# A change to a kernel

A Trainium2 kernel in raw Bass. Each change is traced through the code before it is run; then its result is given, and at the end why.

## The inputs

From the reference program:

~~~python
D_MODEL = 1024
BATCH = 1
SEQ = 256
DEPTH = 2
HEAD_DIM = 64
A_HEADS = 8
A_KV_RANK = 128
IDX_HEADS = 4
IDX_DIM = 64
IDX_TOPK_MAX = 256
B_HEADS = 8
C_HEADS = 16
MOBA_BLOCK = 256
MOBA_TOPK = 3
Q_BLOCK = 128
D_FF = -(-8 * D_MODEL // (3 * 256)) * 256
DEEPNORM_ALPHA = (2 * DEPTH) ** 0.25
DEEPNORM_BETA = (8 * DEPTH) ** -0.25
EVEN_IN = A_HEADS * HEAD_DIM + A_KV_RANK + IDX_HEADS * IDX_DIM + IDX_DIM + IDX_HEADS + 3 * B_HEADS * HEAD_DIM
ODD_IN = 3 * C_HEADS * HEAD_DIM
NEG = -1e30
kernel_name = "hybrid_dsa_stickbreak_moba_deepnorm"
_drawn_inputs = setup_inputs
def setup_inputs(seed: int = 0) -> dict:
    key = jax.random.key(seed)
    ks = jax.random.split(key, 16)
    n_even = (DEPTH + 1) // 2
    n_odd = DEPTH // 2
    f32 = jnp.float32
    nrm = lambda k, shp, s: jax.random.normal(k, shp, f32) * s
    return {
        "x": jax.random.normal(ks[0], (BATCH, SEQ, D_MODEL), f32),
        "even_w_in": nrm(ks[1], (n_even, D_MODEL, EVEN_IN), D_MODEL ** -0.5),
        "even_kv_norm": 1.0 + nrm(ks[2], (n_even, A_KV_RANK), 0.05),
        "even_w_uk": nrm(ks[3], (n_even, A_HEADS, HEAD_DIM, A_KV_RANK), A_KV_RANK ** -0.5),
        "even_w_uv": nrm(ks[4], (n_even, A_HEADS, A_KV_RANK, HEAD_DIM), A_KV_RANK ** -0.5),
        "even_w_out": nrm(ks[5], (n_even, D_MODEL, D_MODEL), D_MODEL ** -0.5 * DEEPNORM_BETA),
        "odd_w_in": nrm(ks[6], (n_odd, D_MODEL, ODD_IN), D_MODEL ** -0.5),
        "odd_w_out": nrm(ks[7], (n_odd, D_MODEL, D_MODEL), D_MODEL ** -0.5 * DEEPNORM_BETA),
        "ln_mix_g": 1.0 + nrm(ks[8], (DEPTH, D_MODEL), 0.05),
        "ln_mix_b": nrm(ks[9], (DEPTH, D_MODEL), 0.02),
        "ffn_gate": nrm(ks[10], (DEPTH, D_MODEL, D_FF), D_MODEL ** -0.5),
        "ffn_up": nrm(ks[11], (DEPTH, D_MODEL, D_FF), D_MODEL ** -0.5),
        "ffn_down": nrm(ks[12], (DEPTH, D_FF, D_MODEL), D_FF ** -0.5 * DEEPNORM_BETA),
        "ln_ffn_g": 1.0 + nrm(ks[13], (DEPTH, D_MODEL), 0.05),
        "ln_ffn_b": nrm(ks[14], (DEPTH, D_MODEL), 0.02),
    }
def setup_inputs(seed=0):
    import zlib
    import numpy as np
    out = dict(_drawn_inputs(seed))
    spreads = {}
    factors = {'even_kv_norm': 8.0}
    for name, (base, spread) in spreads.items():
        noise = np.random.default_rng([zlib.crc32(name.encode()), seed]).standard_normal(out[name].shape)
        drawn = base * np.exp(spread * noise) if base else spread * noise
        out[name] = __import__('jax').numpy.asarray(drawn.astype(out[name].dtype))
    for name, factor in factors.items():
        out[name] = (out[name] * factor).astype(out[name].dtype)
    return out
~~~

## The kernel

This version passes the check below. Parts that the changes do not touch are left out, as marked.

~~~python
from contextlib import ExitStack
import concourse.bass as bass
from concourse import mybir
F32 = mybir.dt.float32
F32R = mybir.dt.float32r
ALU = mybir.AluOpType
ACT = mybir.ActivationFunctionType
AX_X = mybir.AxisListType.X
P = 128
D = 1024
S = 256
KT = D // P
DH = 64
A_HEADS, B_HEADS, C_HEADS, I_HEADS = 8, 8, 16, 4
# ... lines 15 to 28 left out
L1_WHAT = (("v", 1), ("v", 0), ("q", 0), ("k", 0), ("q", 1), ("k", 1), ("q", 2), ("k", 2), ("v", 2), ("q", 3), ("k", 3),
# ... lines 30 to 39 left out
def build(nc, x, xT, stream, w_uk, w_uv, kv_norm, ln_rows, consts, out):
    with ExitStack() as ctx:
# ... lines 42 to 51 left out
        oThi = sb("oThi", [P, KT, S], F32R)
        oTlo = sb("oTlo", [P, KT, S], F32R)
        ahi, alo = oThi, oTlo
# ... lines 55 to 70 left out
        bank = [ctx.enter_context(nc.psum_tensor(f"bank{b}", [P, 512], F32)) for b in range(8)]
# ... lines 72 to 83 left out
        FIRST = [slice(i * CW // 2, (i + 1) * CW // 2) for i in range(2)]
        QUARTER = [slice(i * CW // 4, (i + 1) * CW // 4) for i in range(4)]
# ... lines 86 to 109 left out
        proj_evac = sem("proj_evac")
# ... lines 111 to 121 left out
        scores_done, logits_done, max_done, probs_ready = (
            sem("scores_done"), sem("logits_done"), sem("max_done"), sem("probs_ready"))
        probT_done, probT_ready, pv_done = sem("probT_done"), sem("probT_ready"), sem("pv_done")
        rinv_ready, pnorm_ready, oThi_ready, oTlo_ready = (
            sem("rinv_ready"), sem("pnorm_ready"), sem("oThi_ready"), sem("oTlo_ready"))
        z_done, absz_ready, e_ready, l_ready, sp_ready, sp_masked, rem_done, a_exp, a_masked = (
            sem("z_done"), sem("absz_ready"), sem("e_ready"), sem("l_ready"), sem("sp_ready"), sem("sp_masked"),
            sem("rem_done"), sem("a_exp"), sem("a_masked"))
        acc_done, res_done, stat_done, mv_ready, lnv_ready, rstd_ready, norm_ready = (
            sem("acc_done"), sem("res_done"), sem("stat_done"), sem("mv_ready"), sem("lnv_ready"),
            sem("rstd_ready"), sem("norm_ready"))
        tr0_done, tr1_done, scaled = sem("tr0_done"), sem("tr1_done"), sem("scaled")
        gate_done, silu_ready, amul_ready, ahi_ready, alo_ready = (
            sem("gate_done"), sem("silu_ready"), sem("amul_ready"), sem("ahi_ready"), sem("alo_ready"))
        glo_ready, ulo_ready, gsum_ready, usum_ready = (
            sem("glo_ready"), sem("ulo_ready"), sem("gsum_ready"), sem("usum_ready"))
        stored, rows_done = sem("stored"), sem("rows_done")
        block = ctx.enter_context(nc.Block())
        SLOTS0 = 18
        FILL0 = [(4 + s // 2, s % 2) for s in range(12)] + [(10, 0), (11, 0), (10, 1), (11, 1), (12, 0), (12, 1)]
        Z_AT, R_AT, BV_AT = {0: 0, 5: 1, 8: 2, 11: 3}, {2: 0, 7: 1, 10: 2, 13: 3}, {5: 0, 10: 1, 12: 2, 15: 3}
        S_AT, T_AT, AV_AT = {5: 0, 8: 1, 11: 2, 13: 3}, {8: 0, 11: 1, 13: 2, 15: 3}, {10: 0, 12: 1, 15: 2, 16: 3}
        EARLY = (0, 5, 11)
# ... lines 145 to 154 stand in the diff
            for kind, at in (("B", BV_AT), ("A", AV_AT)):
                if s in at:
                    PV[kind, at[s]] = len(PV)
        for j in range(C_PAIRS):
            PV["C", j] = len(PV)
        SOFT_PV = [PV["A", j] for j in range(A_PAIRS)] + [PV["C", j] for j in range(C_PAIRS)]
        LOOPS = (PAIRS - 3) // 2
        WARM = 11
        FF_SLOT = [t % 4 for t in range(FT - 2)] + [4, 5]
        TR_BANK = (4, 0, 4)
        def o_place(kind, j):
            if kind == "C":
                return bank[3], j % 2, j
            if kind == "A":
                return (bank[6], 0, j) if j < 2 else (bank[3], j - 2, j)
            return bank[1 if j == 3 else 6], 1, 4 + j
# ... lines 171 to 179 stand in the diff
            return bank[t][:].rearrange("p (j g f) -> p j g f", j=2, g=2)
        def tile_bank(t):
            return 2 * ((t + 1) % 2)
        @block.sync
        def _(sp):
            half = (slice(0, HW), slice(HW, CW))
            sp.dma_start(first[:, FIRST[0]], stream[0][:, FIRST[0]]).then_inc(first_loaded[0], 16)
            for j in range(2):
                sp.dma_start(hT[:, 4 * j:4 * j + 4], xT[:, 4 * j:4 * j + 4]).then_inc(xT_loaded[j], 16)
            sp.dma_start(first[:, FIRST[1]], stream[0][:, FIRST[1]]).then_inc(first_loaded[1], 16)
            for c in range(1, L0_FFN):
                for j in range(2):
                    if c > RAW:
                        sp.wait_ge(wlo_ready, 2 * (c - RAW) + j - 1)
                    sp.dma_start(raw[:, c % RAW, half[j]], stream[ORDER[c]][:, half[j]]
                                 ).then_inc(raw_loaded[c % RAW][j], 16)
            def pairs_of_chunks(first, end):
                with sp.Fori(first // RAW, end // RAW) as i:
                    for s in range(RAW):
                        for j in range(2):
                            sp.wait_ge(wlo_ready, 2 * RAW * i + (2 * (s - RAW) + j - 1))
                            sp.dma_start(raw[:, s, half[j]], stream[RAW * i + s][:, half[j]]
                                         ).then_inc(raw_loaded[s][j], 16)
# ... lines 203 to 209 left out
            for t in range(2):
                for a in range(2):
                    cols = slice(a * 512, (a + 1) * 512)
# ... lines 213 to 216 left out
        def _(pool):
# ... lines 218 to 244 left out
            for n in range(4):
                if n % 2 == 0:
                    if n == 0:
                        pool.wait_ge(z_done, B_HEADS)
                    pool.wait_ge(scores_done, A_HEADS if n == 0 else A_HEADS + C_HEADS)
# ... lines 250 to 253 left out
                if n < 3:
                    for b in range(4):
                        part = (slice(None), slice(2 * b, 2 * b + 2), slice(0, P))
                        pool.wait_ge(hT0_ready, 4 * n + b + 1)
                        nc.gpsimd.tensor_tensor(hTlo[part], hT[part], hThi[part].bitcast(F32), ALU.subtract
                                                ).then_inc(hTlo0_ready, 1)
        @block.scalar
        def _(act):
            def split_hi_half(c, j, i=0):
                act.wait_ge(raw_loaded[c % RAW][j], 16 * (c // RAW + c % RAW) + 16 * (RING // RAW) * i)
                nc.scalar.copy(whi[:, c % RING, j * HW:(j + 1) * HW], raw[:, c % RAW, j * HW:(j + 1) * HW]
# ... lines 265 to 268 left out
                for j in range(2):
                    split_hi_half(c, j, i)
            def evac_proj(c, n, dst, scale=1.0):
                act.wait_ge(chunk_used, c + 1)
                nc.scalar.activation(dst, bank[4 + n % 2][:].rearrange("p (t c) -> p t c", t=2), ACT.Copy,
                                     scale=scale).then_inc(proj_evac, 1)
            def exp_rows(n):
                act.wait_ge(max_done, 2 * n + 2)
                p = prob[:, n % 4]
                if n >= 4:
                    act.wait_ge(rinv_ready, n // 2 - 1)
                nc.scalar.activation(p[:, 0:P], p[:, 0:P], ACT.Exp, bias=nmax[:, n % 4, 0:1],
                                     accum_out=rsum[:, n % 4, 0:1])
                nc.scalar.activation(p[:, P:TRI], p[:, P:TRI], ACT.Exp, bias=nmax[:, n % 4, 1:2],
                                     accum_out=rsum[:, n % 4, 1:2]).then_inc(probs_ready, 1)
            def evac_probT(n):
                act.wait_ge(probT_done, n + 1)
                if n >= 4:
                    act.wait_ge(pv_done, SOFT_PV[(n - 4) // 2] + 1)
                nc.scalar.copy(probT[:, n % 4], probT_bank(n)[:, 0:TRI]).then_inc(probT_ready, 1)
            def evac_oT_hi(kind, j):
                o, half, kt = o_place(kind, j)
                act.wait_ge(pv_done, PV[kind, j] + 1)
                nc.scalar.copy(oThi[:, kt, :], o[:, half * S:(half + 1) * S]).then_inc(oThi_ready, 1)
# ... lines 293 to 298 stand in the diff
                act.wait_ge(mv_ready, k + 1)
                nc.scalar.activation(lnv[:, t:t + 1], mv[:, t, 1:2], ACT.Ln, bias=eps[:, 0:1]).then_inc(lnv_ready, 1)
                act.wait_ge(lnv_ready, k + 1)
                nc.scalar.activation(rstd[:, t:t + 1], lnv[:, t:t + 1], ACT.Exp, scale=-0.5).then_inc(rstd_ready, 1)
            def norm(n):
                norm_rstd(n, 0)
                if n == 1:
                    split_hi(NORM_CHUNK[n] + AHEAD - 1)
                for b in range(4):
                    part = (slice(None), slice(2 * b, 2 * b + 2), slice(0, P))
                    turned = turned_pair(n, 0, b)
                    act.wait_ge(tr0_done, 2 * n + b // 2 + 1)
                    nc.scalar.copy(hThi[part], turned).then_inc(hThi0_ready, 1)
                    nc.scalar.copy(hT[part], turned).then_inc(hT0_ready, 1)
                norm_rstd(n, 1)
                split_hi(NORM_CHUNK[n] + AHEAD)
                for b in range(4):
                    act.wait_ge(tr1_done, 2 * n + b // 2 + 1)
                    nc.scalar.copy(hThi[:, 2 * b:2 * b + 2, P:S], turned_pair(n, 1, b)).then_inc(hThi_ready, 1)
            act.preload_act_table_set("natural_log_exp_and_others")
            def first_quarter(i):
                act.wait_ge(first_loaded[i // 2], 16)
                nc.scalar.copy(whi[:, 0, QUARTER[i]], first[:, QUARTER[i]]).then_inc(first_hi, 1)
            first_quarter(0)
            first_quarter(1)
            for b in range(4):
                act.wait_ge(xT_loaded[b // 2], 16)
                nc.scalar.copy(hThi[:, 2 * b:2 * b + 2], hT[:, 2 * b:2 * b + 2]).then_inc(hThi_ready, 1)
# ... lines 327 to 331 left out
            nc.scalar.copy(crawT, bank[4][:, S:2 * S])
            nc.scalar.copy(wT, bank[4][DH:DH + I_HEADS, 0:S])
            nc.scalar.copy(kiT[0:DH], bank[4][0:DH, 0:S])
            nc.scalar.copy(kiT[DH:P], bank[4][0:DH, 0:S]).then_inc(proj_evac, 1)
# ... lines 336 to 359 left out
            nc.scalar.copy(ukT, bank[6][:]).then_inc(ukT_ready, 1)
            act.wait_ge(ctr_done, 1)
            nc.scalar.copy(cT, bank[7][:, S:2 * S]).then_inc(cT_ready, 1)
            evac_proj(3, 3, kT[:, 0:2, :])
            act.wait_ge(kA_done, 1)
            for j in range(2):
                nc.scalar.copy(kT[:, 4 + 2 * j:6 + 2 * j, :], bank[6 + j][:].rearrange("p (k s) -> p k s", k=2)
                               ).then_inc(kA_ready, 1)
            split_hi_half(6, 0)
            def evac_l0(c):
# ... lines 370 to 372 left out
                elif c == 7:
# ... lines 374 to 394 left out
            def stick_exp(m):
                for n in (2 * m, 2 * m + 1):
                    act.wait_ge(rem_done, n + 1)
                    if n >= 2:
                        act.wait_ge(pv_done, PV["B", m - 1] + 1)
                    nc.scalar.activation(stick[:, n % 2, :], bank[n % 2][:, 0:TRI], ACT.Exp).then_inc(a_exp, 1)
            def dsa_exp(j):
                exp_rows(2 * j)
                exp_rows(2 * j + 1)
            def values_hi(s):
                if s in BOTH_AT:
                    evac_both_hi(s)
                elif s in BV_AT:
                    evac_oT_hi("B", BV_AT[s])
                if s in AV_AT and s not in BOTH_AT:
                    evac_oT_hi("A", AV_AT[s])
            for s in range(SLOTS0):
# ... lines 412 to 417 left out
                if s in T_AT:
                    evac_probT(2 * T_AT[s])
                    evac_probT(2 * T_AT[s] + 1)
# ... lines 421 to 431 left out
                elif s in S_AT:
                    dsa_exp(S_AT[s])
            def ffn_rows(L, base):
# ... lines 435 to 444 left out
                for t in range(2):
# ... lines 446 to 448 left out
                    nc.scalar.copy(ahi[:, t, :], bank[4 + t][:, 0:S]).then_inc(ahi_ready, 1)
            def ffn_tile(L, c, t, i=0, more=1, ahi_first=False):
# ... lines 451 to 453 left out
                nc.scalar.copy(gful[:, t % 2], bank[tile_bank(t)][:, S:2 * S]).then_inc(glo_ready, 1)
# ... lines 455 to 460 left out
                nc.scalar.copy(uful[:, t % 2], bank[tile_bank(t) + 1][:, S:2 * S]).then_inc(ulo_ready, 1)
                act.wait_ge(amul_ready, n + 1)
                nc.scalar.copy(ahi[:, FF_SLOT[t], :], aful[:, t % 2]).then_inc(ahi_ready, 1)
                if more and ahi_first:
                    split_hi(c + AHEAD, i)
            def ffn(L):
# ... lines 467 to 477 left out
                for at in range(3):
# ... lines 479 to 481 left out
                    elif more:
                        split_hi(c + at + AHEAD)
            split_hi(NORM_CHUNK[0] + AHEAD - 1)
            norm(0)
            act.preload_act_table_set("silu_and_others")
            ffn(0)
            act.preload_act_table_set("natural_log_exp_and_others")
            norm(1)
            def evac_l1(q):
                what, g = L1_WHAT[q]
                dst = {"q": qT[:, 2 * g:2 * g + 2, :], "k": kT[:, 2 * g:2 * g + 2, :], "v": v[:, :, g * S:(g + 1) * S]}
                if q == 2:
                    act.wait_ge(norm_ready, 8)
                evac_proj(L1_IN + q, 10 + q, dst[what], DH ** -0.5 if what == "q" else 1.0)
            for q in range(4):
                split_hi(L1_IN + q + AHEAD)
                if q < 2:
                    if q == 0:
                        act.wait_ge(rows_done, 2)
                    else:
                        act.wait_ge(chunk_used, L1_IN + 2)
                    nc.scalar.copy(v[:, q, 0:2 * S], bank[4 + q][:]).then_inc(proj_evac, 1)
                else:
                    evac_l1(q)
            for s in range(SLOTS1):
                q, half = FILL1[s]
# ... lines 508 to 522 stand in the diff
            act.preload_act_table_set("natural_log_exp_and_others")
            norm_rstd(3, 0)
            norm_rstd(3, 1)
        @block.vector
        def _(dve):
            def split_lo_half(c, j, i=0):
                cols = slice(j * HW, (j + 1) * HW)
                dve.wait_ge(whi_ready, 2 * c + j - 1 + 2 * RING * i)
                nc.vector.tensor_tensor(wlo[:, c % RING, cols], raw[:, c % RAW, cols],
                                        whi[:, c % RING, cols].bitcast(F32), ALU.subtract).then_inc(wlo_ready, 1)
            def split_lo(c, i=0):
                for j in range(2):
                    split_lo_half(c, j, i)
            def logits(n, slope, table):
                dve.wait_ge(scores_done, n + 1)
                if n >= 4:
                    dve.wait_ge(probT_done, n - 3)
                p = prob[:, n % 4]
                nc.vector.scalar_tensor_tensor(out=p, in0=table, scalar=float(slope), in1=score_bank(n)[:, 0:TRI],
                                               op0=ALU.mult, op1=ALU.add).then_inc(logits_done, 1)
                dve.wait_ge(logits_done, n + 1)
                nc.vector.tensor_reduce(nmax[:, n % 4, 0:1], p[:, 0:P], AX_X, ALU.max, negate=True
                                        ).then_inc(max_done, 1)
                nc.vector.tensor_reduce(nmax[:, n % 4, 1:2], p[:, P:TRI], AX_X, ALU.max, negate=True
                                        ).then_inc(max_done, 1)
            def normalise(j):
                b = slice(2 * (j % 2), 2 * (j % 2) + 2)
                dve.wait_ge(probs_ready, 2 * j + 2)
                if j >= 2:
                    dve.wait_ge(pnorm_ready, 2 * j - 2)
                nc.vector.reciprocal(rinv[:, b], rsum[:, b]).then_inc(rinv_ready, 1)
                dve.wait_ge(rinv_ready, j + 1)
                for n in (2 * j, 2 * j + 1):
                    p = prob[:, n % 4]
                    nc.vector.tensor_scalar(p[:, 0:P], p[:, 0:P], rinv[:, n % 4, 0:1], None, ALU.mult)
                    nc.vector.tensor_scalar(p[:, P:TRI], p[:, P:TRI], rinv[:, n % 4, 1:2], None, ALU.mult
                                            ).then_inc(pnorm_ready, 1)
            def evac_oT_lo(kind, j):
                o, half, kt = o_place(kind, j)
                dve.wait_ge(oThi_ready, PV[kind, j] + 1)
                nc.vector.tensor_tensor(oTlo[:, kt, :], o[:, half * S:(half + 1) * S], oThi[:, kt, :].bitcast(F32),
                                        ALU.subtract).then_inc(oTlo_ready, 1)
            def evac_both_lo(s):
# ... lines 566 to 571 stand in the diff
                    dve.wait_ge(x_loaded, 16)
                for t in range(2):
                    k = 2 * n + t
                    for a in range(2):
                        hh = h[:, t, a * 512:(a + 1) * 512]
                        if t and a:
                            dve.wait_ge(chunk_used, NORM_CHUNK[n] + 1)
                        else:
                            dve.wait_ge(acc_done, 3 * n + 2 * t + a + 1)
                        nc.vector.scalar_tensor_tensor(out=hh, in0=hh, scalar=ALPHA, in1=bank[4 + 2 * t + a][:],
                                                       op0=ALU.mult, op1=ALU.add).then_inc(res_done, 1)
                        dve.wait_ge(res_done, 2 * k + a + 1)
                        nc.vector.bn_stats(stats[:, t, 6 * a:6 * a + 6], hh).then_inc(stat_done, 1)
                        if n == 1 and t == 1 and a == 0:
                            split_lo_half(NORM_CHUNK[n] + AHEAD - 1, 0)
                    dve.wait_ge(stat_done, 2 * k + 2)
                    nc.vector.bn_aggr(mv[:, t], stats[:, t]).then_inc(mv_ready, 1)
                    dve.wait_ge(mv_ready, k + 1)
                    dve.wait_ge(rows_loaded, 32 * (n + 1))
                    for a in range(2):
                        cols = slice(a * 512, (a + 1) * 512)
                        nc.vector.scalar_tensor_tensor(out=h[:, t, cols], in0=h[:, t, cols], scalar=mv[:, t, 0:1],
                                                       in1=grow[:, cols], op0=ALU.subtract, op1=ALU.mult
                                                       ).then_inc(scaled, 1)
                    dve.wait_ge(rstd_ready, k + 1)
                    for a in range(2):
                        cols = slice(a * 512, (a + 1) * 512)
# ... lines 599 to 606 left out
                for b in range(4):
                    part = (slice(None), slice(2 * b, 2 * b + 2), slice(P, S))
                    dve.wait_ge(hThi_ready, 4 * (n + 1) + 2 * (b // 2) + 2)
                    nc.vector.tensor_tensor(hTlo[part], turned_pair(n, 1, b), hThi[part].bitcast(F32), ALU.subtract
                                            ).then_inc(hTlo_ready, 1)
                split_lo(NORM_CHUNK[n] + AHEAD)
            def first_quarter(i):
                dve.wait_ge(first_hi, i + 1)
                nc.vector.tensor_tensor(wlo[:, 0, QUARTER[i]], first[:, QUARTER[i]],
                                        whi[:, 0, QUARTER[i]].bitcast(F32), ALU.subtract).then_inc(first_lo, 1)
            first_quarter(0)
            for b in range(4):
                dve.wait_ge(hThi_ready, b + 1)
                nc.vector.tensor_tensor(hTlo[:, 2 * b:2 * b + 2], hT[:, 2 * b:2 * b + 2],
                                        hThi[:, 2 * b:2 * b + 2].bitcast(F32), ALU.subtract).then_inc(hTlo_ready, 1)
# ... lines 622 to 628 left out
            cols = (slice(0, P), slice(P, TRI))
# ... lines 630 to 682 left out
            def values_lo(s):
                if s in BOTH_AT:
                    evac_both_lo(s)
                elif s in BV_AT:
                    evac_oT_lo("B", BV_AT[s])
                if s in AV_AT and s not in BOTH_AT:
                    evac_oT_lo("A", AV_AT[s])
            for s in range(SLOTS0):
                if s - 1 in S_AT:
                    normalise(S_AT[s - 1])
# ... lines 693 to 695 left out
                if s in S_AT:
                    for n in (2 * S_AT[s], 2 * S_AT[s] + 1):
                        logits(n, 2.0 ** (-8.0 * (n + 1) / A_HEADS), dsel[:])
# ... lines 699 to 708 left out
            def ffn_rows(L, base):
                for t in range(2):
                    toks = slice(t * P, (t + 1) * P)
# ... lines 712 to 717 left out
                for t in range(2):
# ... lines 719 to 721 left out
                    nc.vector.tensor_tensor(alo[:, t, :], bank[4 + t][:, 0:S], ahi[:, t, :].bitcast(F32),
                                            ALU.subtract).then_inc(alo_ready, 1)
            def ffn_tile(L, c, t, i=0, more=1, alo_first=False):
# ... lines 725 to 740 left out
                nc.vector.tensor_tensor(alo[:, FF_SLOT[t], :], aful[:, t % 2], ahi[:, FF_SLOT[t], :].bitcast(F32),
                                        ALU.subtract).then_inc(alo_ready, 1)
                if more and alo_first:
                    split_lo(c + AHEAD, i)
            def ffn(L):
                base = L0_FFN if L == 0 else L1_FFN
                ffn_rows(L, base)
                for t in (2, 3):
                    ffn_tile(L, base + t, t)
                with dve.Fori(0, LOOPS) as i:
                    for j in range(2):
                        c = base + 4 + 3 * j
                        split_lo(c + AHEAD, i)
                        ffn_tile(L, c + 1, 4 + 2 * j, i)
                        ffn_tile(L, c + 2, 5 + 2 * j, i)
                c = base + 4 + RING * LOOPS
                for at in range(3):
                    more = c + at + AHEAD < CHUNKS
                    if at < 2:
                        ffn_tile(L, c + at, 4 + 4 * LOOPS + at, 0, more, at == 1)
                    elif more:
                        split_lo(c + at + AHEAD)
            split_lo(NORM_CHUNK[0] + AHEAD - 1)
            norm(0)
            ffn(0)
            norm(1)
            for q in range(4):
# ... lines 768 to 779 stand in the diff
            ffn(1)
            norm(3)
        @block.tensor
        def _(pe):
            mm = nc.tensor.matmul
            HT_PASSES = ((whi, hThi), (whi, hTlo), (wlo, hThi))
            AT_PASSES = ((whi, ahi), (whi, alo), (wlo, ahi))
            def chunk(c, i=0):
                pe.wait_ge(wlo_ready, 2 * c + 2 * RING * i)
            def cols_out(dst, slot, off, first=False):
                for k in range(KT):
                    if first and k % 2 == 0:
                        pe.wait_ge(hTlo_ready, k // 2 + 1)
                    for j, (w, a) in enumerate(HT_PASSES):
                        last = mm(dst, w[:, slot, off + k * P:off + (k + 1) * P], a[:, k, :],
                                  start=(k == 0 and j == 0), stop=(k == KT - 1 and j == 2))
                return last
            def halves_out(dst, slot, off):
                for k in range(KT):
                    mm(dst[:], whi[:, slot, off + k * P:off + (k + 1) * P],
                       hTs[:, k].rearrange("p j s -> p (j s)"), start=(k == 0), stop=False)
                for k in range(KT):
                    last = mm(dst[:, 0:S], wlo[:, slot, off + k * P:off + (k + 1) * P], hThi[:, k, :],
                              start=False, stop=(k == KT - 1))
                return last
            def rows_out(dst, slot, t, n=0):
                def products(k, hi):
                    for j, (w, a) in enumerate(HT_PASSES):
# ... lines 808 to 825 left out
            def rows_wide(n, t, slots, dst):
                hi_ready, lo_ready, base = ((hThi0_ready, hTlo0_ready, 4 * (n - 1)) if t == 0 else
                                            (hThi_ready, hTlo_ready, 4 * n))
                toks = slice(t * P, (t + 1) * P)
                for k in range(KT):
                    cols = slice(k * S, (k + 1) * S)
# ... lines 832 to 840 left out
            def proj_quarter(c, n, half, part, is_v):
                if half == 0 and part == 0:
                    chunk(c)
                    if n >= 2:
                        pe.wait_ge(proj_evac, n - 1)
                dst = bank[4 + n % 2][:, half * S:(half + 1) * S]
                for k in range(part * 4, part * 4 + 4):
                    for j, (w, a) in enumerate(HT_PASSES):
# ... lines 849 to 855 left out
            def proj_half(c, n, half, is_v):
                if half == 0:
                    chunk(c)
                    if n >= 2:
                        pe.wait_ge(proj_evac, n - 1)
# ... lines 861 to 867 left out
            def out_part(c, kts, t, a, start=False, stop=False):
                for j in range(2):
                    for q, (w, o) in enumerate(AT_PASSES):
# ... lines 871 to 875 left out
            def out_chunk(c, kts, start=False):
                for t in range(2):
                    for a in range(2):
                        last = out_part(c, kts, t, a, start)
                last.then_inc(chunk_used, 1)
            def last_out(parts, n, rest=None):
                for c, kts, alos in parts:
                    chunk(c)
                    if alos:
                        pe.wait_ge(alo_ready, alos)
                    end = c == parts[-1][0]
                    for a in range(2):
                        last = out_part(c, kts, 0, a, stop=end)
                        if end:
                            last.then_inc(acc_done, 1)
                for a in range(2):
                    if a == 1 and rest:
                        out_part(*rest, 1, 1).then_inc(chunk_used, 1)
                    for c, kts, _ in parts:
                        last = out_part(c, kts, 1, a, stop=(c == parts[-1][0]))
                        if a == 1:
                            last.then_inc(chunk_used, 1)
                    if a == 0:
                        last.then_inc(acc_done, 1)
# ... lines 900 to 906 stand in the diff
                        pe.wait_ge(a_exp, B_HEADS)
                elif n < A_HEADS - 2:
                    pe.wait_ge(oTlo_ready, n)
                for b in range(3):
                    last = nc.tensor.transpose(probT_bank(n)[:, b * P:(b + 1) * P], prob[:, n % 4, b * P:(b + 1) * P],
                                               ident)
                last.then_inc(probT_done, 1)
            def score_pair(j, q_at, k_at):
                for t in range(2):
                    for e in range(2):
                        rows = slice(DH * e, DH * e + DH)
                        last = mm(score_bank(2 * j + e)[:, t * P:t * P + (t + 1) * P],
                                  qT[rows, q_at, t * P:(t + 1) * P], kT[rows, k_at, 0:(t + 1) * P],
                                  start=True, stop=True)
                        if t == 1:
                            last.then_inc(scores_done, 1)
            def value_pair(kind, j, v_at, a):
                o, half, _ = o_place(kind, j)
                for e in range(2):
                    rows = o[DH * e:DH * e + DH, half * S:(half + 1) * S]
                    mm(rows, v[:, 0, v_at + e * DH:v_at + (e + 1) * DH], a[e][:, 0:S], start=True, stop=False)
                for e in range(2):
                    rows = o[DH * e:DH * e + DH, half * S:(half + 1) * S]
                    last = mm(rows[:, P:S], v[:, 1, v_at + e * DH:v_at + (e + 1) * DH], a[e][:, S:TRI],
                              start=False, stop=True)
                last.then_inc(pv_done, 1)
# ... lines 933 to 943 left out
            for tile in range(2):
                for b in range(KT // 2):
                    for j, (w, a) in enumerate(((whi, hThi), (wlo, hThi), (whi, hTlo))):
# ... lines 947 to 949 left out
                        elif j == 1:
# ... lines 951 to 971 left out
            pe.wait_ge(proj_evac, 2)
# ... lines 973 to 997 left out
            def stick_scores(m):
                pe.wait_ge(proj_evac, 8 if m >= 2 else 4)
                if m:
                    pe.wait_ge(a_exp, 2 * m)
                for e in range(2):
                    rows = slice(DH * e, DH * e + DH)
                    mm(bank[e][:, 0:S], kT[rows, m, 0:P], qT[rows, m, :], start=True, stop=False,
                       skip_group_check=True)
                for e in range(2):
                    rows = slice(DH * e, DH * e + DH)
# ... lines 1008 to 1013 left out
                    mm(z[:, 0:S], negtri, sp_t[:, 0:S], start=False, stop=False, skip_group_check=True)
                    mm(z[:, P:S], negones, sp_t[:, S:TRI], start=False, stop=False, skip_group_check=True)
                    mm(z[:, S:TRI], negtri, sp_t[:, S:TRI], start=False, stop=True, skip_group_check=True
                       ).then_inc(rem_done, 1)
            def stick_values(m):
                pe.wait_ge(proj_evac, 10 if m >= 2 else 5)
                pe.wait_ge(a_masked, 2 * m + 2)
                if m:
                    pe.wait_ge(oTlo_ready, PV["B", m])
                    if m < 3:
                        pe.wait_ge(probT_ready, 2 * m)
                else:
                    pe.wait_ge(kA_ready, 2)
                value_pair("B", m, m * P, (stick[:, 0], stick[:, 1]))
            def dsa_values(j):
                pe.wait_ge(vA_ready, 2)
                pe.wait_ge(probT_ready, 2 * j + 2)
                if j < 2:
                    pe.wait_ge(oTlo_ready, PV["A", j] - 1)
                elif j == 2:
                    pe.wait_ge(logits_done, A_HEADS)
                else:
                    pe.wait_ge(oTlo_ready, PV["A", 3])
                value_pair("A", j, 512 + j * P, (probT[:, 2 * j % 4], probT[:, (2 * j + 1) % 4]))
# ... lines 1038 to 1044 stand in the diff
            def fill_l0(c, half, part):
                if c < L0_OUT:
                    proj_quarter(c, c, half, part, c in (4, 9))
                    return
                kts, pair = L0_KTS[c]
                if part == 0:
                    if half == 0:
                        chunk(c)
                        pe.wait_ge(oTlo_ready, PV[pair] + 1)
                        if c == 10:
                            pe.wait_ge(proj_evac, L0_OUT - 1)
                    elif c == 10:
                        pe.wait_ge(oTlo_ready, PV["A", 1] + 1)
                        pe.wait_ge(probT_ready, A_HEADS - 2)
                elif c == 10 and half == 0:
                    pe.wait_ge(proj_evac, L0_OUT)
                if (c, half, part) != (12, 1, 1):
                    last = out_part(c, kts, half, part, c == 10)
                    if half == 1 and part == 1:
                        last.then_inc(chunk_used, 1)
            def visit_l0(s):
                if s in T_AT:
                    transpose_probs(2 * T_AT[s])
                    transpose_probs(2 * T_AT[s] + 1)
# ... lines 1069 to 1078 left out
                if s in S_AT:
                    j = S_AT[s]
                    pe.wait_ge(proj_evac, 9 if j >= 2 else 6)
# ... lines 1082 to 1084 left out
                    else:
                        pe.wait_ge(logits_done, 2 * j)
                    score_pair(j, 4 + j, 4 + j)
# ... lines 1088 to 1094 left out
            pe.wait_ge(oTlo_ready, A_PAIRS + B_PAIRS)
# ... lines 1096 to 1120 left out
            def ffn(L, n):
# ... lines 1122 to 1124 left out
                two = slice(base % RING, base % RING + 2)
# ... lines 1126 to 1147 left out
                gate_up(L, c + 1, 2 * p + 5)
                last_out([(c + 2 + j, FF_SLOT[2 * (p + j):2 * (p + j) + 2], FT * L + 2 * (p + j) + 2)
                          for j in range(3)], n + 1)
            ffn(0, 0)
            norm_transposes(1, 0)
            chunk(L1_IN + 1)
            pe.wait_ge(proj_evac, 10)
            both = slice((L1_IN + 1) % RING, L1_IN % RING + 1, RING - 1)
            rows_wide(2, 0, both, bank[4][:]).then_inc(rows_done, 1)
            norm_transposes(1, 1)
            rows_wide(2, 1, both, bank[5][:]).then_inc(chunk_used, 2)
            for q in (2, 3):
                for half in range(2):
                    proj_half(L1_IN + q, 10 + q, half, False)
            def fill_l1(q, half, part):
                c = L1_IN + q
                if q < 12:
                    proj_quarter(c, 10 + q, half, part, L1_WHAT[q][0] == "v")
                    return
                q -= 12
                if part == 0:
                    if half == 0:
                        chunk(c)
# ... lines 1171 to 1198 stand in the diff
            ffn(1, 2)
def _blocks(w, cols):
    return w[:, cols].reshape(KT, P, -1).transpose(1, 0, 2)
def _tiles(w, start, n):
    import numpy as np
    return np.stack([_blocks(w, slice(start + P * j, start + P * (j + 1))) for j in range(n)], 1)
def _rows(w, kt):
    return w[kt * P:(kt + 2) * P].reshape(2, P, -1).transpose(1, 0, 2)
def weight_stream(w_in0, w_out0, w_in1, w_out1, gate, up, down):
    import numpy as np
    ckv, qi, ki, qb = 512, 640, 896, 964
    kb, vb = qb + 512, qb + 1024
    chunks = []
    def add(*parts):
        chunks.append(np.concatenate([p.reshape(P, -1) for p in parts], 1))
    keys = np.concatenate([w_in0[:, ki:ki + DH + I_HEADS], w_in0[:, ki:ki + DH - I_HEADS]], 1)
    add(_tiles(keys, 0, 1), _blocks(w_in0, slice(ckv, ckv + P)))
    add(_tiles(w_in0, qi, 2))
    add(_tiles(w_in0, 0, 2))
    add(_tiles(w_in0, 256, 2))
    for g in range(2):
        add(_tiles(w_in0, qb + S * g, 2))
        add(_tiles(w_in0, kb + S * g, 2))
        add(_blocks(w_in0, slice(vb + S * g, vb + S * (g + 1))))
# ... lines 1223 to 1225 left out
    def ffn(L):
        def gu(t):
            add(_tiles(gate[L], t * P, 1), _tiles(up[L], t * P, 1))
        for t in range(2):
            cols = slice(t * P, (t + 1) * P)
# ... lines 1231 to 1240 left out
    for g in range(4):
        if g == 0:
            add(_blocks(w_in1, slice(2 * D, 2 * D + S)))
        add(_tiles(w_in1, S * g, 2))
        add(_tiles(w_in1, D + S * g, 2))
        if g > 0:
            add(_blocks(w_in1, slice(2 * D + S * g, 2 * D + S * (g + 1))))
# ... lines 1248 to 1258 left out
def kernel(**inputs):
# ... lines 1260 to 1265 left out
    arrays = {
# ... lines 1267 to 1271 left out
        "w_uv_in": a["even_w_uv"][0].transpose(1, 0, 2).reshape(P, A_HEADS * DH),
# ... lines 1273 to 1288 left out
~~~

## The check

Each version is built for the chip and then run in the instruction-level simulator with its race detector on. The run must end, and the outputs must be finite and agree with the reference within bounds. A version can fail by a data race, a semaphore race, a deadlock, NaN or inf, wrong values, a read of memory that it has not written, or a refusal by the build. The simulator fills memory that was never written with NaN and refuses most reads of bytes that still belong to an earlier tile.

## Change 1, to the kernel above

~~~diff
--- before.py
+++ after.py
@@ -145,10 +145,11 @@
         BOTH_AT = (10, 12)
         SLOTS1 = 22
         FILL1 = [(4 + s // 2, s % 2) for s in range(SLOTS1)]
-        C_START = (0, 2, 5, 7, 10, 12, 15, 17)
-        CS_AT = {u: j for j, u in enumerate(C_START)}
-        CT_AT = {u + 2: j for j, u in enumerate(C_START)}
-        CV_AT = {u + 3: j for j, u in enumerate(C_START)}
+        C_START = (0, 5, 10, 15)
+        CS_AT = {u: r for r, u in enumerate(C_START)}
+        CL_AT = {u + e: 2 * r + e for r, u in enumerate(C_START) for e in range(2)}
+        CT_AT = {u + 4: r for r, u in enumerate(C_START)}
+        CV_AT = {u + 5: r for r, u in enumerate(C_START)}
         A_PAIRS, B_PAIRS, C_PAIRS = A_HEADS // 2, B_HEADS // 2, C_HEADS // 2
         PV = {}
         for s in range(SLOTS0):
@@ -171,9 +172,9 @@
         def both_kts(s):
             return slice(AV_AT[s], 5 + BV_AT[s], 4 + BV_AT[s] - AV_AT[s])
         def probT_bank(n):
-            return bank[2] if n >= A_HEADS else bank[2 * (n % 2)] if n >= A_HEADS - 2 else bank[7 - n % 2]
+            return bank[n % 4] if n >= A_HEADS else bank[2 * (n % 2)] if n >= A_HEADS - 2 else bank[7 - n % 2]
         def score_bank(n):
-            return bank[n % 2] if n >= A_HEADS else bank[2 + n % 2]
+            return bank[(0, 1, 6, 7)[n % 4]] if n >= A_HEADS else bank[2 + n % 2]
         def turned_pair(n, t, b):
             return bank[TR_BANK[n] + 2 * t + b // 2][:, b % 2 * S:(b % 2 + 1) * S].rearrange("p (k s) -> p k s", k=2)
         def rows_bank(t):
@@ -293,6 +294,10 @@
             def evac_both_hi(s):
                 act.wait_ge(pv_done, PV["A", AV_AT[s]] + 1)
                 nc.scalar.copy(oThi[:, both_kts(s), :], bank[6][:].rearrange("p (k s) -> p k s", k=2)
+                               ).then_inc(oThi_ready, 2)
+            def evac_moba_hi(r):
+                act.wait_ge(pv_done, PV["C", 2 * r + 1] + 1)
+                nc.scalar.copy(oThi[:, 2 * r:2 * r + 2, :], bank[3][:].rearrange("p (k s) -> p k s", k=2)
                                ).then_inc(oThi_ready, 2)
             def norm_rstd(n, t):
                 k = 2 * n + t
@@ -508,15 +513,14 @@
                 if half == 0 and 4 < q <= 12:
                     evac_l1(q - 1)
                 if s in CV_AT:
-                    evac_oT_hi("C", CV_AT[s])
+                    evac_moba_hi(CV_AT[s])
                 if s in CT_AT:
-                    evac_probT(A_HEADS + 2 * CT_AT[s])
+                    for n in range(4 * CT_AT[s], 4 * CT_AT[s] + 4):
+                        evac_probT(A_HEADS + n)
                 fill_split_hi(L1_IN + q + AHEAD, half)
-                if s in CT_AT:
-                    evac_probT(A_HEADS + 2 * CT_AT[s] + 1)
-                if s in CS_AT:
-                    exp_rows(A_HEADS + 2 * CS_AT[s])
-                    exp_rows(A_HEADS + 2 * CS_AT[s] + 1)
+                if s in CL_AT:
+                    exp_rows(A_HEADS + 2 * CL_AT[s])
+                    exp_rows(A_HEADS + 2 * CL_AT[s] + 1)
             norm(2)
             act.preload_act_table_set("silu_and_others")
             ffn(1)
@@ -566,6 +570,11 @@
                 dve.wait_ge(oThi_ready, PV["A", AV_AT[s]] + 1)
                 nc.vector.tensor_tensor(oTlo[:, both_kts(s), :], bank[6][:].rearrange("p (k s) -> p k s", k=2),
                                         oThi[:, both_kts(s), :].bitcast(F32), ALU.subtract).then_inc(oTlo_ready, 2)
+            def evac_moba_lo(r):
+                pairs = slice(2 * r, 2 * r + 2)
+                dve.wait_ge(oThi_ready, PV["C", 2 * r + 1] + 1)
+                nc.vector.tensor_tensor(oTlo[:, pairs, :], bank[3][:].rearrange("p (k s) -> p k s", k=2),
+                                        oThi[:, pairs, :].bitcast(F32), ALU.subtract).then_inc(oTlo_ready, 2)
             def norm(n):
                 last = n == 3
                 if n == 0:
@@ -768,12 +777,12 @@
                 split_lo(L1_IN + q + AHEAD)
             for s in range(SLOTS1):
                 q, half = FILL1[s]
-                if s - 1 in CS_AT:
-                    normalise(A_PAIRS + CS_AT[s - 1])
                 if s in CV_AT:
-                    evac_oT_lo("C", CV_AT[s])
-                if s in CS_AT:
-                    for hd in (2 * CS_AT[s], 2 * CS_AT[s] + 1):
+                    evac_moba_lo(CV_AT[s])
+                if s - 1 in CL_AT:
+                    normalise(A_PAIRS + CL_AT[s - 1])
+                if s in CL_AT:
+                    for hd in (2 * CL_AT[s], 2 * CL_AT[s] + 1):
                         logits(A_HEADS + hd, 2.0 ** (-8.0 * (hd + 1) / C_HEADS), dcaus)
                 split_lo_half(L1_IN + q + AHEAD, half)
             norm(2)
@@ -900,7 +909,8 @@
             def transpose_probs(n):
                 pe.wait_ge(pnorm_ready, n + 1)
                 if n >= A_HEADS:
-                    pe.wait_ge(probT_ready, n)
+                    if n % 4 == 3 and n > A_HEADS + 3:
+                        pe.wait_ge(oTlo_ready, PV["C", (n - A_HEADS) // 2 - 1])
                 elif n % 2 == 0:
                     pe.wait_ge(probT_ready, n)
                     if n == A_HEADS - 2:
@@ -1038,7 +1048,7 @@
             def moba_values(j):
                 pe.wait_ge(proj_evac, 10 + (2 if j < 4 else L1_WHAT.index(("v", j // 2)) + 1))
                 pe.wait_ge(probT_ready, A_HEADS + 2 * j + 2)
-                pe.wait_ge(oTlo_ready, PV["C", j])
+                pe.wait_ge(oTlo_ready, PV["C", j - j % 2])
                 n = A_HEADS + 2 * j
                 value_pair("C", j, j * P, (probT[:, n % 4], probT[:, (n + 1) % 4]))
             L0_KTS = {10: ((4, 5), ("B", 1)), 11: ((0, 1), ("A", 1)), 12: ((6, 7), ("B", 3)), 13: ((2, 3), ("A", 3))}
@@ -1171,28 +1181,33 @@
                         pe.wait_ge(oTlo_ready, PV["C", 2 * q + 1] + 1)
                         if q == 0:
                             pe.wait_ge(proj_evac, 21)
+                    elif q == 0:
+                        pe.wait_ge(logits_done, A_HEADS + C_HEADS)
                 elif q == 0 and half == 0:
                     pe.wait_ge(proj_evac, 22)
                 if (q, half, part) != (2, 1, 1):
                     last = out_part(c, (2 * q, 2 * q + 1), half, part, q == 0)
                     if half == 1 and part == 1:
                         last.then_inc(chunk_used, 1)
+            def moba_scores(r):
+                pe.wait_ge(proj_evac, 10 + L1_WHAT.index(("k", r)) + 1)
+                for j in (2 * r, 2 * r + 1):
+                    if r:
+                        pe.wait_ge(logits_done, A_HEADS + 2 * j - 2)
+                        pe.wait_ge(probT_ready, A_HEADS + 2 * j - 2)
+                    score_pair(A_PAIRS + j, j, j)
             for s in range(SLOTS1):
                 if s in CV_AT:
-                    moba_values(CV_AT[s])
+                    moba_values(2 * CV_AT[s])
+                    moba_values(2 * CV_AT[s] + 1)
+                if s in CS_AT and s:
+                    moba_scores(CS_AT[s])
                 if s in CT_AT:
-                    transpose_probs(A_HEADS + 2 * CT_AT[s])
+                    for n in range(4 * CT_AT[s], 4 * CT_AT[s] + 4):
+                        transpose_probs(A_HEADS + n)
+                fill_l1(*FILL1[s], 0)
                 if s == 0:
-                    fill_l1(*FILL1[s], 0)
-                if s in CS_AT:
-                    j = CS_AT[s]
-                    pe.wait_ge(proj_evac, 10 + L1_WHAT.index(("k", j // 2)) + 1)
-                    pe.wait_ge(logits_done, A_HEADS + 2 * j)
-                    score_pair(A_PAIRS + j, j, j)
-                if s:
-                    fill_l1(*FILL1[s], 0)
-                if s in CT_AT:
-                    transpose_probs(A_HEADS + 2 * CT_AT[s] + 1)
+                    moba_scores(0)
                 fill_l1(*FILL1[s], 1)
             pe.wait_ge(oTlo_ready, A_PAIRS + B_PAIRS + C_PAIRS)
             last_out(((L1_OUT + 3, (6, 7), 0),), 2, rest=(L1_OUT + 2, (4, 5)))
~~~

### Trace

1. The diff in its order.
- Tables: `C_START` becomes (0, 5, 10, 15). CS_AT is {0, 5, 10, 15}, CL_AT is {0:0, 1:1, 5:2, 6:3, 10:4, 11:5, 15:6, 16:7}, CT_AT is {4, 9, 14, 19} and CV_AT is {5, 10, 15, 20}.
- Banks for n >= 8: `probT_bank` is `bank[n % 4]` and `score_bank` is 0, 1, 6, 7.
- ACT: new `evac_moba_hi` reads all of bank 3 and adds 2 to oThi_ready. The slot body does four probT evacuations and exp by CL_AT.
- DVE: new `evac_moba_lo` adds 2 to oTlo_ready. Normalise and logits go by CL_AT.
- PE: `transpose_probs` drops its probT_ready wait and adds an oTlo_ready wait for n % 4 == 3. `moba_values` waits on PV["C", j - j % 2]. `fill_l1` gains a logits_done wait. `moba_scores` is new and the slot loop is reordered.

2. Do the score banks start free? At s = 0, `moba_scores(0)` writes n = 8..11 to banks 0, 1, 6, 7 and waits for no logits. Banks 0 and 1 held `turned_pair(1, 0, b)`. The t = 0 `rows_wide` is given hThi0_ready and hTlo0_ready, though its wait lines are left out; pool's hTlo follows hT0_ready, which ACT raises after both of its reads. Banks 6 and 7 held the t = 1 accumulators. DVE read those before `h` tile 1 was normalised and transposed. Printed structure supports free banks, with the exact waits unseen.

3. Later score rounds. For r = 1, j = 2 waits for logits_done >= 10 and probT_ready >= 10, so banks 0 and 1 are clear of logits 8, 9 and probT 8, 9. j = 3 waits for 12 on both, and banks 6 and 7 were read by logits 10 and 11. For r = 3, j = 6 waits for 18 and 18, covering n = 16, 17. These hold.

4. Prob slots. `logits(12)` waits for probT_done >= 9, which the transpose of n = 8 at slot 4 gives. `logits(14)` waits for 11. `exp_rows(12)` waits for rinv_ready >= 5, from `normalise(4)` at DVE slot 1. Slot reuse is closed by those lines.

5. Transposes. At s = 4, n = 8..11 go to banks 0, 1, 2, 3 after pnorm_ready 9..12. `pnorm_ready` comes after `logits` read banks 0 and 1. Bank 2 and n = 12, 13: at s = 9 bank 0 holds score 12, whose logits precede pnorm 13. n = 14 in bank 2 follows the evacuation of n = 10, because `moba_values(1)` waited for probT_ready >= 12. n = 15 in bank 3 waits for oTlo_ready >= PV["C", 2] = 10, so pair 0/1 has left bank 3. The removed wait is replaced for every transpose destination.

6. Bank 3 now has two tenants: probT for n % 4 == 3, and the value output, since `o_place("C", j)` returns `bank[3], j % 2, j`. Step 5 covered values followed by a transpose. Is the other direction covered, a transpose followed by values?
- PE s = 4: `transpose_probs(11)` writes bank 3 columns 0:384 and raises probT_done to 12.
- ACT s = 4: evacuations of 8, 9, 10, 11 raise probT_ready to 9, 10, 11, 12. The last reads `probT_bank(11)[:, 0:TRI]`, bank 3.
- PE s = 5: `moba_values(0)` waits for proj_evac >= 12, probT_ready >= `A_HEADS + 2 * j + 2` = 10, and oTlo_ready >= PV["C", 0] = 8. Then `value_pair` writes `bank[3][.., 0:S]` with start=True.
A value of 10 says that the copy of n = 9 is done. The copies of n = 10 and n = 11 may be pending. The write lands in bank 3 columns 0:256, exactly what the copy of n = 11 reads.

7. Could another PE wait between the two order them? After the transposes at s = 4 comes `fill_l1(6, 0, 0)`: `chunk(c)` and proj_evac >= n - 1 = 15 for n = 16. The 15th proj_evac is `evac_l1(4)`, done by ACT at s = 2. The chunk wait for L1_IN + 6 is met by splits issued AHEAD chunks earlier; AHEAD's value is left out, but its uses (`AHEAD - 1`, `q + AHEAD`) make it at least 1, so those splits precede ACT's slot 4 or at least do not follow the evacuation of n = 11 there. `fill_l1(6, 0, 1)` has part 1 and meets no wait. At s = 5 `moba_values(0)` comes first, ahead of scores and fill. oTlo_ready >= 8 is layer 0's total. Nothing orders ACT's read of n = 11 before the write.

8. Does the old arrangement matter? Before, probT lived in bank 2 and the values in bank 3, so the wait of 10 for pair 0 concerned only its SBUF operands probT 0 and 1. The shared bank makes it insufficient. `moba_values(1)` waits for 12, but it follows the offending write. The pattern recurs: `moba_values(2)` waits for 14 while n = 15 needs 16, then 18 against 20, and 22 against 24. The PSUM page of the Trainium skill says that a TensorE write and a ScalarE read on one bank and quadrant at once is a collision, and asks for semaphore guards by bank.

9. Remaining places: deadlock. ACT s = 5 waits for pv_done 10, given by PE's values at s = 5. DVE s = 5 waits for oThi_ready 10, after that. PE s = 5 scores need proj_evac 16, from `evac_l1(5)` at ACT s = 4. r = 2 needs 18, from `evac_l1(7)` at s = 8; r = 3 needs 21, from `evac_l1(10)` at s = 14. Values of j = 4 need 19, and j = 6 needs 22 from s = 16. The fill at s = 17 waits for logits_done 24, from DVE s = 16. No cycle appears.

10. Counts of the merged evacuations: oThi_ready and oTlo_ready rise 8, 10, 12, 14, 16. `PV["C", 2r + 1] + 1` gives 10, 12, 14, 16 on oThi_ready, and the final wait is for 16. The fill waits 10, 12, 14 are reached by slots 5, 10, 15. Operands are a 512-column read of one bank and F32R SBUF outputs, as in `evac_both_hi`.

11. Weighing. The counts, slots and progress hold. The one fault is the unordered pair on bank 3: ACT's copy of probT 11 against the first matmul of `moba_values(0)`, in every round. In time, two projection quarters lie between the transposes and the values, so the values may well come out right, yet an ordering check should report the pair. No refusal, hang or NaN is expected earlier. The forecast is a data race on PSUM bank 3.

Verdict before the run: it fails with a data race (chance of passing: 6 in 100).

### Result

The version failed with a data race.

~~~text
PsumBankConflict: PSUM bank conflict (core 0): PE WRITE(bank3) and the earlier Activation READ(bank3) both use PSUM bank 3, partitions 0-31, and nothing orders them: the earlier instruction is Activation instruction #342 and engine PE is only synchronized with Activation instructions through #340.
Prior Instruction I-960 : ACT TensorCopy wait:S[pv_done]>=8 out=[dt.float32@probT_set+1152:[[1536, 128], [1, 384]]] in=[dt.float32@bank3_set:[[512, 128], [1, 384]]]  update:S[probT_ready]++1
Current Instruction I-4329 :  PE Matmult wait:S[oTlo_ready]>=8 out=[dt.float32@bank3_set:[[512, 64], [1, 256]]] in=[dt.float32@probT_set:[[1536, 128], [1, 256]], dt.float32@v_set:[[2048, 128], [1, 64]]] start_tensor_calc=True stop_tensor_calc=False tile_size=(128, 64) tile_position=(0, 0) 
~~~

## Trying a fix

Step 6 of the trace found this fault. ACT #342, writing `probT_set+1152`, is the copy of n = 11 from bank 3; PE's first matmul of `moba_values(0)`, carrying oTlo_ready >= 8, follows a probT_ready wait of only 10. Each even pair needs its round's fourth copy.

~~~diff
--- before.py
+++ after.py
@@ -1048,5 +1048,5 @@
             def moba_values(j):
                 pe.wait_ge(proj_evac, 10 + (2 if j < 4 else L1_WHAT.index(("v", j // 2)) + 1))
-                pe.wait_ge(probT_ready, A_HEADS + 2 * j + 2)
+                pe.wait_ge(probT_ready, A_HEADS + 2 * (j - j % 2) + 4)
                 pe.wait_ge(oTlo_ready, PV["C", j - j % 2])
                 n = A_HEADS + 2 * j
~~~

The waits become 12, 16, 20 and 24 for even pairs, so each bank 3 copy ends before the values overwrite it; odd pairs keep their counts. ACT makes the four copies at slots 4, 9, 14 and 19 without needing that round's values, so no cycle arises. Banks 0, 1, 2, 6 and 7 appear guarded by the printed waits. The remaining risk is a hidden fault in left-out lines, such as the first use of banks 6 and 7. Chance of passing: 87 in 100.

The patched version passed the check.

The run confirms that waits of 12, 16, 20 and 24 order bank 3's copies before the values and bring no deadlock; the forecast's doubt about left-out lines did not come true. The patched version was not run on a chip. The patch cures the fault and keeps the whole change. It gives up only the overlap of an even pair's values with the copies of its round's last two probabilities. The code shows no other place to mend.

## Why change 1 failed

A write that brings a new tenant into a PSUM bank has to be ordered after the other engines' last reads of the earlier tenant in the quadrants that it writes. In the passing kernel the wait `A_HEADS + 2 * j + 2` sufficed because probT was in `bank[2]` and the values in bank 3, so it only had to cover the SBUF operands.

The rule that nothing may leave the pair unordered comes from the message. The Trainium skill's PSUM page adds that a TensorE write and a ScalarE read in one bank and quadrant at once collide. A chip is exposed to that, or to overwritten probabilities, if timing slips (not run).

The trace in hindsight. The forecast was right. Step 6 decided it; only its word "exactly" is loose, since the copy of n = 11 reads columns 0:384 and the write covers 0:256 of them. Step 2 left the `rows_wide` waits unseen, step 7 leaned on the left-out value of AHEAD, and step 9's 22 for the last values needs the cut end of `L1_WHAT`. The result settles step 7's doubt: PE was synchronized only through #340. Step 8's later rounds (14 against 16, 18 against 20, 22 against 24) recount correctly, but the failing run stopped at the first pair and shows none of them; the patched version raises those waits to 16, 20 and 24.

To carry over. When a change moves a buffer into a PSUM bank that another product already uses, recount the wait before each writer of that bank against the last reader of the other tenant, in both directions; a count that covers the SBUF operands may fall short of it.
